# Turning each attention head's normalised output with Vector-engine block transposes in SBUF instead of TensorE transposes through PSUM bank 6

A Trainium2 kernel in raw Bass, reviewed for correctness before it was run.

## The reference

~~~python
import math
import jax, jax.numpy as jnp
from jax import lax
import numpy as np
D_MODEL = 2048
BATCH = 1
SEQ = 256
DEPTH = 1
CHUNK = 64
Q_BLOCK = 128
MIX_WIDTH = D_MODEL
DIFF_HEADS = 4
DIFF_QK_DIM = 128
DIFF_V_DIM = 2 * DIFF_QK_DIM
DIFF_WIDTH = DIFF_HEADS * DIFF_V_DIM
GMLP_CHUNK = 128
GMLP_GROUPS = 8
GMLP_GROUP_DIM = 128
GMLP_WIDTH = GMLP_GROUPS * GMLP_GROUP_DIM
IN_DIM = 3 * DIFF_HEADS * 2 * DIFF_QK_DIM // 2 * 2 // 2 * 1 + 0
IN_DIM = 2 * (DIFF_HEADS * 2 * DIFF_QK_DIM) + DIFF_WIDTH + 2 * GMLP_WIDTH
NUM_BUCKETS = 32
MAX_DISTANCE = 128
FFN_HIDDEN = ((8 * D_MODEL // 3 + 255) // 256) * 256
PLE_DIM = 256
EPS = 1e-6
NEG_INF = -1e30
def rms_norm(x, g):
    x32 = x.astype(jnp.float32)
    y = x32 * lax.rsqrt(jnp.mean(x32 * x32, axis=-1, keepdims=True) + EPS)
    return (y * g.astype(jnp.float32)).astype(x.dtype)
def layer_norm(x, g, b):
    x32 = x.astype(jnp.float32)
    mu = jnp.mean(x32, axis=-1, keepdims=True)
    xc = x32 - mu
    y = xc * lax.rsqrt(jnp.mean(xc * xc, axis=-1, keepdims=True) + EPS)
    return (y * g.astype(jnp.float32) + b.astype(jnp.float32)).astype(x.dtype)
def t5_bucket(rel):
    half = NUM_BUCKETS // 2
    max_exact = half // 2
    ret = jnp.where(rel > 0, half, 0)
    n = jnp.abs(rel)
    nf = jnp.maximum(n, 1).astype(jnp.float32)
    large = max_exact + (jnp.log(nf / max_exact) / math.log(MAX_DISTANCE / max_exact)
                         * (half - max_exact)).astype(jnp.int32)
    large = jnp.minimum(large, half - 1)
    return ret + jnp.where(n < max_exact, n, large)
def diff_attention(q, k, v, lam, rel_bias):
    seq = q.shape[1]
    scale = DIFF_QK_DIM ** -0.5
    outs = []
    for blk in range(seq // Q_BLOCK):
        q0, q1 = blk * Q_BLOCK, (blk + 1) * Q_BLOCK
        qb, kb, vb = q[:, q0:q1], k[:, :q1], v[:, :q1]
        qpos = jnp.arange(q0, q1, dtype=jnp.int32)
        kpos = jnp.arange(q1, dtype=jnp.int32)
        logits = jnp.einsum('bqhmd,bkhmd->bhmqk', qb, kb).astype(jnp.float32) * scale
        bias = rel_bias[t5_bucket(kpos[None, :] - qpos[:, None])]
        bias = jnp.transpose(bias, (2, 0, 1)).astype(jnp.float32)
        mask = (kpos[None, :] // CHUNK) <= (qpos[:, None] // CHUNK)
        logits = jnp.where(mask, logits + bias[None, :, None], NEG_INF)
        probs = jax.nn.softmax(logits, axis=-1)
        attn = probs[:, :, 0] - lam * probs[:, :, 1]
        outs.append(jnp.einsum('bhqk,bkhe->bqhe', attn.astype(v.dtype), vb))
    return jnp.concatenate(outs, axis=1)
def gmlp_spatial_gate(u, vg, ln_g, ln_b, ws, bs):
    bsz, seq, _ = u.shape
    nb = seq // GMLP_CHUNK
    vn = layer_norm(vg, ln_g, ln_b).reshape(bsz, nb, GMLP_CHUNK, GMLP_GROUPS, GMLP_GROUP_DIM)
    pos = jnp.arange(GMLP_CHUNK)
    mask = (pos[None, :] // CHUNK) <= (pos[:, None] // CHUNK)
    ws_m = jnp.where(mask[None], ws, jnp.zeros_like(ws))
    s = jnp.einsum('gij,bnjgc->bnigc', ws_m, vn) + jnp.transpose(bs)[None, None, :, :, None]
    out = u.reshape(bsz, nb, GMLP_CHUNK, GMLP_GROUPS, GMLP_GROUP_DIM) * s
    return out.reshape(bsz, seq, GMLP_WIDTH)
def first_inputs(seed: int = 0) -> dict:
    key = jax.random.key(seed)
    ks = jax.random.split(key, 24)
    f32 = jnp.float32
    nrm = lambda k, shape, s: jax.random.normal(k, shape, f32) * s
    gain = lambda k, shape: 1.0 + 0.05 * jax.random.normal(k, shape, f32)
    return {
        "x": jax.random.normal(ks[0], (BATCH, SEQ, D_MODEL), f32),
        "p": jax.random.normal(ks[1], (DEPTH, BATCH, SEQ, PLE_DIM), f32),
        "w_in": nrm(ks[2], (DEPTH, D_MODEL, IN_DIM), D_MODEL ** -0.5),
        "w_out": nrm(ks[3], (DEPTH, MIX_WIDTH, D_MODEL), MIX_WIDTH ** -0.5),
        "attn_norm_g": gain(ks[4], (DEPTH, D_MODEL)),
        "ffn_norm_g": gain(ks[5], (DEPTH, D_MODEL)),
        "final_norm_g": gain(ks[6], (D_MODEL,)),
        "lambda_q1": nrm(ks[7], (DEPTH, DIFF_QK_DIM), 0.1),
        "lambda_k1": nrm(ks[8], (DEPTH, DIFF_QK_DIM), 0.1),
        "lambda_q2": nrm(ks[9], (DEPTH, DIFF_QK_DIM), 0.1),
        "lambda_k2": nrm(ks[10], (DEPTH, DIFF_QK_DIM), 0.1),
        "subln_g": gain(ks[11], (DEPTH, DIFF_V_DIM)),
        "rel_bias": nrm(ks[12], (NUM_BUCKETS, DIFF_HEADS), 0.2),
        "gmlp_ln_g": gain(ks[13], (DEPTH, GMLP_WIDTH)),
        "gmlp_ln_b": nrm(ks[14], (DEPTH, GMLP_WIDTH), 0.02),
        "gmlp_ws": nrm(ks[15], (DEPTH, GMLP_GROUPS, GMLP_CHUNK, GMLP_CHUNK), GMLP_CHUNK ** -0.5),
        "gmlp_b": gain(ks[16], (DEPTH, GMLP_GROUPS, GMLP_CHUNK)),
        "ffn_w1": nrm(ks[17], (DEPTH, D_MODEL, FFN_HIDDEN), D_MODEL ** -0.5),
        "ffn_w3": nrm(ks[18], (DEPTH, D_MODEL, FFN_HIDDEN), D_MODEL ** -0.5),
        "ffn_w2": nrm(ks[19], (DEPTH, FFN_HIDDEN, D_MODEL), FFN_HIDDEN ** -0.5),
        "pl_w_up": nrm(ks[20], (DEPTH, PLE_DIM, D_MODEL), PLE_DIM ** -0.5),
        "pl_w_gate": nrm(ks[21], (DEPTH, D_MODEL, D_MODEL), D_MODEL ** -0.5),
    }
def first_block(x, p, w_in, w_out, attn_norm_g, ffn_norm_g, final_norm_g,
              lambda_q1, lambda_k1, lambda_q2, lambda_k2, subln_g, rel_bias,
              gmlp_ln_g, gmlp_ln_b, gmlp_ws, gmlp_b, ffn_w1, ffn_w3, ffn_w2,
              pl_w_up, pl_w_gate):
    bsz, seq, _ = x.shape
    qk_cols = DIFF_HEADS * 2 * DIFF_QK_DIM
    splits = [qk_cols, 2 * qk_cols, 2 * qk_cols + DIFF_WIDTH,
              2 * qk_cols + DIFF_WIDTH + GMLP_WIDTH]
    h = x
    for i in range(DEPTH):
        a = rms_norm(h, attn_norm_g[i])
        z = a @ w_in[i]
        zq, zk, zv, zu, zg = jnp.split(z, splits, axis=-1)
        q = zq.reshape(bsz, seq, DIFF_HEADS, 2, DIFF_QK_DIM)
        k = zk.reshape(bsz, seq, DIFF_HEADS, 2, DIFF_QK_DIM)
        v = zv.reshape(bsz, seq, DIFF_HEADS, DIFF_V_DIM)
        lam_init = 0.8 - 0.6 * math.exp(-0.3 * i)
        lam = (jnp.exp(jnp.sum(lambda_q1[i].astype(jnp.float32) * lambda_k1[i].astype(jnp.float32)))
               - jnp.exp(jnp.sum(lambda_q2[i].astype(jnp.float32) * lambda_k2[i].astype(jnp.float32)))
               + lam_init)
        o_diff = diff_attention(q, k, v, lam, rel_bias)
        o_diff = rms_norm(o_diff, subln_g[i]) * (1.0 - lam_init)
        o_diff = o_diff.reshape(bsz, seq, DIFF_WIDTH)
        o_gmlp = gmlp_spatial_gate(jax.nn.gelu(zu), jax.nn.gelu(zg),
                                   gmlp_ln_g[i], gmlp_ln_b[i], gmlp_ws[i], gmlp_b[i])
        mixed = jnp.concatenate([o_diff.astype(h.dtype), o_gmlp.astype(h.dtype)], axis=-1)
        h = h + mixed @ w_out[i]
        f = rms_norm(h, ffn_norm_g[i])
        h = h + (jax.nn.silu(f @ ffn_w1[i]) * (f @ ffn_w3[i])) @ ffn_w2[i]
        h = h + (p[i] @ pl_w_up[i]) * jax.nn.sigmoid(h @ pl_w_gate[i])
    return rms_norm(h, final_norm_g)
N_META = 16
POOL_WIDTH = D_MODEL
POOL_WINDOWS = (2, 4, 8, 16)
N_POOL_GROUPS = len(POOL_WINDOWS)
POOL_GROUP = POOL_WIDTH // N_POOL_GROUPS
CONV_WIDTH = D_MODEL
CONV_K = 3
N_BRANCHES = 2
FFN_HIDDEN_2 = ((8 * D_MODEL // 3 + 255) // 256) * 256
IN_PROJ_WIDTH = POOL_WIDTH + 3 * CONV_WIDTH + N_BRANCHES * D_MODEL
def rms_norm_2(x, g):
    xf = x.astype(jnp.float32)
    y = xf * lax.rsqrt(jnp.mean(xf * xf, axis=-1, keepdims=True) + EPS)
    return (y * g.astype(jnp.float32)).astype(x.dtype)
def causal_multiscale_pool(u):
    b, l, _ = u.shape
    ug = u.reshape(b, l, N_POOL_GROUPS, POOL_GROUP).astype(jnp.float32)
    c = jnp.concatenate([jnp.zeros((b, 1, N_POOL_GROUPS, POOL_GROUP), jnp.float32),
                         jnp.cumsum(ug, axis=1)], axis=1)
    t1 = jnp.arange(1, l + 1, dtype=jnp.float32)
    outs = []
    for gi, w in enumerate(POOL_WINDOWS):
        cg = c[:, :, gi]
        c_lag = jnp.pad(cg, ((0, 0), (w - 1, 0), (0, 0)))[:, :l]
        win_sum = cg[:, 1:] - c_lag
        count = jnp.minimum(t1, jnp.float32(w))[None, :, None]
        outs.append(win_sum / count - ug[:, :, gi])
    return jnp.stack(outs, axis=2).astype(u.dtype)
def causal_depthwise_conv(v, w):
    l = v.shape[1]
    vp = jnp.pad(v, ((0, 0), (CONV_K - 1, 0), (0, 0)))
    return sum(w[k][None, None, :] * vp[:, k:k + l] for k in range(CONV_K))
def second_inputs(seed: int = 0) -> dict:
    key = jax.random.key(seed)
    ks = jax.random.split(key, 16)
    f32 = jnp.float32
    nrm = lambda k, shape, scale: jax.random.normal(k, shape, f32) * scale
    return {
        "x": nrm(ks[0], (BATCH, SEQ, D_MODEL), 1.0),
        "meta_tokens": nrm(ks[1], (N_META, D_MODEL), 1.0),
        "norm_mix_g": 1.0 + nrm(ks[2], (D_MODEL,), 0.02),
        "w_in": nrm(ks[3], (D_MODEL, IN_PROJ_WIDTH), D_MODEL ** -0.5),
        "b_gate": nrm(ks[4], (N_BRANCHES * D_MODEL,), 0.02),
        "pool_w": nrm(ks[5], (N_POOL_GROUPS, POOL_GROUP, POOL_GROUP), POOL_GROUP ** -0.5),
        "pool_scale": 1.0 + nrm(ks[6], (POOL_WIDTH,), 0.02),
        "conv_w": nrm(ks[7], (CONV_K, CONV_WIDTH), CONV_K ** -0.5),
        "conv_out_w": nrm(ks[8], (CONV_WIDTH, D_MODEL), CONV_WIDTH ** -0.5),
        "w_o": nrm(ks[9], (D_MODEL, D_MODEL), D_MODEL ** -0.5),
        "norm_ffn_g": 1.0 + nrm(ks[10], (D_MODEL,), 0.02),
        "w_gate_up": nrm(ks[11], (D_MODEL, 2 * FFN_HIDDEN_2), D_MODEL ** -0.5),
        "w_down": nrm(ks[12], (FFN_HIDDEN_2, D_MODEL), FFN_HIDDEN_2 ** -0.5),
        "norm_final_g": 1.0 + nrm(ks[13], (D_MODEL,), 0.02),
    }
def second_block(x, meta_tokens, norm_mix_g, w_in, b_gate, pool_w, pool_scale, conv_w,
              conv_out_w, w_o, norm_ffn_g, w_gate_up, w_down, norm_final_g):
    b = x.shape[0]
    meta = jnp.broadcast_to(meta_tokens[None].astype(x.dtype), (b, N_META, D_MODEL))
    h = jnp.concatenate([meta, x], axis=1)
    splits = np.cumsum([POOL_WIDTH, CONV_WIDTH, CONV_WIDTH, CONV_WIDTH, D_MODEL]).tolist()
    for _ in range(DEPTH):
        hn = rms_norm_2(h, norm_mix_g)
        proj = hn @ w_in
        u, gb_in, gc_in, v_in, ga_lin, gbr_lin = jnp.split(proj, splits, axis=-1)
        pooled = causal_multiscale_pool(u)
        y_a = jnp.einsum("blgc,gcd->blgd", pooled, pool_w).reshape(b, -1, POOL_WIDTH)
        y_a = y_a * pool_scale
        y_b = (gb_in * causal_depthwise_conv(gc_in * v_in, conv_w)) @ conv_out_w
        gates = jax.nn.sigmoid(jnp.concatenate([ga_lin, gbr_lin], axis=-1) + b_gate)
        g_a, g_b = jnp.split(gates, 2, axis=-1)
        h = h + (g_a * y_a + g_b * y_b) @ w_o
        hn = rms_norm_2(h, norm_ffn_g)
        gate, up = jnp.split(hn @ w_gate_up, 2, axis=-1)
        h = h + (jax.nn.silu(gate) * up) @ w_down
    out = rms_norm_2(h, norm_final_g)
    return out[:, N_META:]
def setup_inputs(seed=0):
    out = dict(first_inputs(seed))
    for name, value in second_inputs(seed + 1).items():
        if name != "x":
            out[name + "_2"] = value
    return out
def reference(
    x, p, w_in, w_out, attn_norm_g, ffn_norm_g, final_norm_g, lambda_q1, lambda_k1, lambda_q2,
    lambda_k2, subln_g, rel_bias, gmlp_ln_g, gmlp_ln_b, gmlp_ws, gmlp_b, ffn_w1, ffn_w3, ffn_w2,
    pl_w_up, pl_w_gate, meta_tokens_2, norm_mix_g_2, w_in_2, b_gate_2, pool_w_2, pool_scale_2,
    conv_w_2, conv_out_w_2, w_o_2, norm_ffn_g_2, w_gate_up_2, w_down_2, norm_final_g_2,
):
    x = first_block(
        x, p, w_in, w_out, attn_norm_g, ffn_norm_g, final_norm_g, lambda_q1, lambda_k1,
        lambda_q2, lambda_k2, subln_g, rel_bias, gmlp_ln_g, gmlp_ln_b, gmlp_ws, gmlp_b, ffn_w1,
        ffn_w3, ffn_w2, pl_w_up, pl_w_gate,
    )
    return second_block(
        x, meta_tokens_2, norm_mix_g_2, w_in_2, b_gate_2, pool_w_2, pool_scale_2, conv_w_2,
        conv_out_w_2, w_o_2, norm_ffn_g_2, w_gate_up_2, w_down_2, norm_final_g_2,
    )
_drawn_inputs = setup_inputs
def setup_inputs(seed=0):
    import zlib
    import numpy as np
    out = dict(_drawn_inputs(seed))
    spreads = {}
    factors = {'lambda_k1': 2.957,
     'lambda_q2': 2.884,
     'gmlp_ln_b': 7.168,
     'norm_mix_g_2': 2.977,
     'b_gate_2': 8.0,
     'pool_scale_2': 30.933,
     'norm_ffn_g_2': 14.984,
     'norm_final_g_2': 7.719}
    for name, (base, spread) in spreads.items():
        noise = np.random.default_rng([zlib.crc32(name.encode()), seed]).standard_normal(out[name].shape)
        drawn = base * np.exp(spread * noise) if base else spread * noise
        out[name] = __import__('jax').numpy.asarray(drawn.astype(out[name].dtype))
    for name, factor in factors.items():
        out[name] = (out[name] * factor).astype(out[name].dtype)
    return out
~~~

## The kernel before

This version passed the check below.

Parts that the change does not touch are left out, as marked.

~~~python
import math
from contextlib import ExitStack
import numpy as np
import concourse.bass as bass
from concourse import mybir
ALU = mybir.AluOpType
ACT = mybir.ActivationFunctionType
AXX = mybir.AxisListType.X
F32 = mybir.dt.float32
F32R = mybir.dt.float32r
P = 128
D = 2048
T = 256
META = 16
TM = META + T
KT = D // P
GC = 512
MT = GC // P
HID = 5632
HEADS = 4
CHUNK = 64
EPS = 1e-6
QSCALE = 128 ** -0.5
LAM_INIT = 0.8 - 0.6 * math.exp(-0.3 * 0)
NEG = -1e30
LINE = 512
WINDOWS = (2, 4, 8, 16)
WIDEST_FIRST = (3, 2, 1, 0)
VT0 = META - 2
BROW = 576
TOKEN_AT = 16
LOW_AT = 320
TV = TM - VT0
META_RUNS = ((VT0, META), (12, VT0), (8, 12), (0, 8))
RAWS = 4
RING = 4
AHEAD = 3
DVE_COLS = ((0, 256), (256, 768), (768, 1280))
ACT_COLS = ((1280, 1664), (1664, 2048))
# ... lines 40 to 42 left out
X_BANK = (2, 3, 4, 5, 6, 7, 2, 3)
BAND = P + T
# ... lines 45 to 105 left out
PER = {
    "res_ffn": (2, 0, 2, 1), "part": (0, 0, 0, 0), "gate": (0, 0, 1, 0), "up": (0, 1, 1, 1),
    "plgate": (5, 2, 4, 1), "ga": (0, 0, 1, 0), "gbr": (0, 0, 1, 0), "cv": (1, 0, 0, 0),
    "cg": (5, 0, 0, 0), "cb": (0, 1, 1, 1), "cout": (0, 1, 1, 1), "res_ffn2": (3, 0, 2, 1),
    "tpart": (0, 0, 0, 0),
}
MORE = {"res_ffn": 2, "res_ffn2": 2, "part": 1, "res_gate": 1, "gate": 1, "up": 1, "plgate": 3, "ga": 2, "gbr": 1,
        "cg": 1, "cb": 1, "cout": 1, "u2": 2, "cv": 0}
SIDE = {
    ("v", 0): ["keep_x0"], ("v", 1): ["turn_x2"], ("v", 2): ["keep_x1"], ("v", 3): ["turn_x3"], ("v", 4): ["squares0", "keep_x2"],
    ("v", 5): ["squares1", "keep_x3"], ("v", 6): ["squares2"], ("v", 7): ["squares3"], ("v", 8): ["token_rstd"],
    ("v", 9): ["copy_relb", "first_v"], ("v", 10): ["row_rstd"], ("v", 11): ["lines", "row_out"], ("v", 12): ["line_out", "turn_ws"],
    ("v", 13): ["ws_out"], ("v", 15): ["read_bias"], ("qk", 1): ["lambda"], ("qk", 2): ["ws_sums"], ("qk", 3): ["ws_turn0"],
    ("qk", 4): ["ws_turn1"], ("qk", 5): ["ws_turn2"], ("qk", 6): ["mask_bias"], ("qk", 7): ["ws_turn3"], ("qk", 10): ["read_sums"], ("out", 9): ["meta_squares"],
    ("g", 3): ["ws_bias"], ("u", 10): ["spatial0"], ("u", 12): ["spatial1"],
    ("u", 15): ["gate_mix1", "settle"], ("out", 3): ["turn_p"], ("out", 7): ["settle"],
    ("f1_up0", 6): ["first_ffn_rstd"], ("f1_up0", 7): ["settle"],
    ("plup", 2): ["last_residual"], ("plup", 3): ["split_meta"], ("ga", 6): ["double_rstd"], ("ga", 7): ["settle"],
    ("f2_up0", 6): ["ffn_rstd"], ("f2_up0", 7): ["settle"], ("f2_up0", 11): ["load_final_gain"],
}
EACH_TURN = {("f2_up0", 1): 0, ("f2_up0", 4): 1, ("f2_up0", 9): 2, ("f2_up0", 12): 3}
for _head in range(HEADS):
    for _step, _at in (("scores", 0), ("turn", 4), ("pv", 6), ("head_norm", 7), ("turn_out", 10)):
        _n = 1 + 6 * _head + _at
        SIDE.setdefault(("g", _n) if _n < 16 else ("u", _n - 16), []).append((_step, _head))
SIDE[("u", 0)] = ["norm_stats"]
SIDE[("u", 1)].append("norm_root")
SIDE[("u", 5)] = ["norm_scale"]
SIDE.setdefault(("u", 14), []).append("gate_mix0")
EVERY_TURN = {("f2_up1", 0): (0, 248), ("f2_up2", 0): (0, 248), ("conv", 16): (0, P), ("conv", 40): (0, P)}
FIRST_TURN = {("f1_up0", 8): (0, P), ("f1_up0", 9): (1, P), ("f1_up0", 10): (2, P), ("pool", 0): (0, P), ("pool", 1): (1, P),
              ("u", 2): (0, P), ("u", 4): (0, P), ("u", 8): (0, P), ("u", 11): (0, P),
              ("f2_up0", 8): (0, P), ("ga", 8): (0, P), ("conv", 17): (1, P), ("conv", 41): (1, P)}
def steps_of(seg, at, t):
    first = FIRST_TURN.get((seg.name, at)) if t == 0 else None
    return first or EVERY_TURN.get((seg.name, at))
class Tally:
    def __init__(self, sem):
        self.sem, self.n, self.turn, self.per = sem, 0, None, 0
    def mark(self, ins):
        ins.then_inc(self.sem, 1)
        self.n += 1
    def skip(self, k=1):
        self.n += k
    def now(self):
        return self.n if self.turn is None else self.turn * self.per + self.n
def turns_of(eng, seg, tallies, run, lead=0):
    per = [sum(PER.get(kind, (0,) * 4)[i] for kind in seg.kinds) for i in range(4)]
# ... lines 154 to 159 left out
    elif left > 1:
        start = {i: t.n for i, t in tallies.items()}
        with eng.Fori(whole, seg.turns) as turn:
            for i, t in tallies.items():
                t.turn, t.per, t.n = turn, per[i], start[i] - whole * per[i]
            run(turn, None)
        for i, t in tallies.items():
            moved = t.n - (start[i] - whole * per[i])
            assert moved == per[i], (seg.name, seg.kinds, i, moved, per[i])
            t.turn, t.n = None, start[i] + left * per[i]
def bass_two_blocks(nc, ins, out):
    SEGS, TOTAL = schedule()
    with ExitStack() as ctx:
        def sem(name):
            return ctx.enter_context(nc.semaphore(name))
        def sb(name, shape, dt=F32):
            return ctx.enter_context(nc.sbuf_tensor(name, shape, dt))
        def overlay(**shapes):
            with ExitStack() as own:
                return [own.enter_context(nc.sbuf_tensor(n, s[0], s[1])) if isinstance(s, tuple) else
                        own.enter_context(nc.sbuf_tensor(n, s, F32)) for n, s in shapes.items()]
# ... lines 181 to 185 left out
        A = sb("A", [P, KT, 2 * T], F32R)
        line, _, = overlay(line=[P, LINE], pad_line=[P, 1])
        _, qk = overlay(pad_qk=[P, 8 * BROW], qk=[P, 16, T])
        _, xtok = overlay(pad_x=[P, 8 * BROW], xtok=[P, 2, D])
        B = sb("B", [P, KT, BROW], F32R)
        h = sb("h", [P, KT, T])
        pb_copy = sb("pb_copy", [P, MT, T])
        work = sb("work", [P, MT, T])
        ident = sb("ident", [P, P])
        ones = sb("ones", [P, P])
        r_row = sb("r_row", [P, TM])
        vec2 = sb("vec2", [P, V2N])
        vec1 = sb("vec1", [P, V1K])
        small = sb("small", [P, 64])
        r_fin = sb("r_fin", [P, T])
        sumsq = sb("sumsq", [P, 2, T])
        ln_stats = sb("ln_stats", [P, 24])
        metaT = sb("metaT", [P, KT, META])
        p_in = sb("p_in", [P, 2, T])
        V, U, Gt, bias, wsT, bs_row, probs, probsT = overlay(
            V=[P, 2, 1024], U=[P, 8, T], Gt=[P, 2, 1024], bias=[P, HEADS, T], wsT=[P, 8, P], bs_row=[P, 8, P],
            probs=[P, 2, 3 * P], probsT=[P, 3 * P])
        o_head = work[:, 0:2, :]
        _, relb_in, meta_in, vin1, vin2, relb, onehot, lamv, rb = overlay(
            v_skip=[P, 2048 - 8], relb_in=[32, HEADS], meta_in=[P, 2 * P], vin1=[V1N, P], vin2=[V2N, P], relb=[32, HEADS, 32],
            onehot=[32, LINE], lamv=[P, 4, P], rb=[P, 2, P])
        _, ws_in = overlay(ws_skip=[P, 2 * 1024 + 2048 + 2048 + 1024 + 1024 + 1024], ws_in=[P, 8, P])
        silu_s, UP, _, PT = overlay(silu_s=[P, MT, T], UP=[P, KT, T], pad_pt=[P, 32], PT=([P, 2, 2 * T], F32R))
        G1, G2 = overlay(G1=[P, KT, T], G2=[P, KT, T])
        _, win_a, win_b, win_c = overlay(g1_a=[P, KT * T], win_a=[P, MT, TM], win_b=[P, MT, TM], win_c=[P, MT, TM])
        _, cvv, cvg, cvo = overlay(g1_b=[P, KT * T], cvv=[P, MT, TV], cvg=[P, MT, TV], cvo=[P, MT, T])
        _, HT, gfin_row = overlay(silu_b=[P, MT * T], HT=[P, 2, D], gfin_row=[P, D])
        sb("arena", [P, 10368])
        ps = ctx.enter_context(nc.psum_tensor("ps", [P, 8, 512], F32))
        row_sums = nc.dram_tensor("gate_row_sums", [8, P], F32, kind="Internal").ap()
        skew = nc.dram_tensor("skewed_lines", [HEADS, P, LINE + 1], F32, kind="Internal").ap()
        raw_landed = [sem(f"raw_landed{i}") for i in range(RAWS)]
        hi_ready, lo_ready, pieces_used = sem("hi_ready"), sem("lo_ready"), sem("pieces_used")
        psum_free = sem("psum_free")
        act_ready = sem("act_ready")
        v_step, s_step = sem("v_step"), sem("s_step")
        to_act, to_dve = sem("to_act"), sem("to_dve")
        v_to_pe, s_to_pe, pe_done = sem("v_to_pe"), sem("s_to_pe"), sem("pe_done")
        consts_set, gain_landed = sem("consts_set"), sem("attn_gain_landed")
# ... lines 230 to 243 left out
        NTABLES = 19
# ... lines 245 to 254 left out
        R = r_row[:, META:TM]
        B_high, B_low = B[:, :, 0:T], B[:, :, LOW_AT:LOW_AT + T]
        A_parts, B_parts = (A[:, :, 0:T], A[:, :, T:2 * T]), (B_high, B_low)
        token_parts = B[:, :, TOKEN_AT:TOKEN_AT + T], B[:, :, TOKEN_AT + T:TOKEN_AT + 2 * T]
        meta_low = tiny[:, 0, 0:MT * META].rearrange("p (k t) -> p k t", k=MT)
        V8 = V[:, :, :].rearrange("p a (k t) -> p (a k) t", t=T)
        o_sq = tiny[:, :, 0:T]
        p_turned = work[:, 0:2, :]
        ws_total = ln_stats[:, 0:8]
        ln_cols = r_fin[:, 0:V1N - V1K]
        r_tok = small[:, 0:2]
        @block.sync
        def _(sp):
# ... lines 268 to 275 left out
            for seg in SEGS:
                def run(turn, t):
                    done = 0
                    for name, row, col, step in seg.loads if seg.name != "plup" else seg.loads[::2]:
# ... lines 280 to 306 left out
        PLUP = next(s for s in SEGS if s.name == "plup")
        QK = next(s for s in SEGS if s.name == "qk")
# ... lines 309 to 314 left out
        def _(pool):
            pool.memset(ident[:, :], 0.0).then_inc(consts_set, 1)
            pool.memset(ones[:, :], 1.0).then_inc(consts_set, 1)
            pool.wait_ge(consts_set, 2)
# ... lines 319 to 352 left out
            small_loads(3)
        def first_tile(seg, turn, g):
            if seg.kinds == ["gate", "up"]:
                return turn * MT
# ... lines 357 to 361 left out
        def walk(eng, tallies, split, evacuate, side, each_turn, last):
            at = {"split": AHEAD}
            for seg in SEGS:
                def run(turn, t):
# ... lines 366 to 372 left out
                    for g, kind in enumerate(seg.kinds):
                        G = turn * len(seg.kinds) + seg.g0 + g
# ... lines 375 to 400 left out
        def _(act):
# ... lines 402 to 408 left out
            def split(n, slot):
# ... lines 410 to 416 left out
                act.activation(hi[:, slot % RING], raw[:, raw_slot, 2 * (slot % 2):2 * (slot % 2) + 2, :],
                               ACT.Copy).then_inc(hi_ready, 1)
            def turn_landed(n, slot):
                s = slot % (2 * RAWS)
# ... lines 421 to 521 left out
            def rsqrt_start(var, mid, r):
# ... lines 523 to 525 left out
                own.mark(act.activation(mid, var, ACT.Ln))
                wait(own)
                given.mark(act.activation(r, mid, ACT.Exp, scale=-0.5))
            def side(step, G, more):
# ... lines 530 to 536 left out
                elif step in ("squares0", "squares1", "squares2", "squares3"):
                    c = int(step[-1])
                    a, b = c // 2, c % 2
                    own.mark(act.activation(pb_copy[:, :, :], xtok[:, a, b * 1024:(b + 1) * 1024].rearrange("p (k t) -> p k t", k=4),
                                            ACT.Square, accum_out=small[:, 2 + c:3 + c]))
                    wait(own)
                elif step == "token_rstd":
                    more()
# ... lines 545 to 550 left out
                elif step == "line_out":
                    wait(pe_out)
                    pe_in.mark(act.activation(line[:, 0:BAND], ps[:, 7, 0:BAND], ACT.Copy))
                    wait(pe_in)
                    act.dma_start(skew[:, :, :].rearrange("h (r i) c -> (h r) i c", i=4)[:, :, 0:BAND],
                                  line[:, 0:BAND].unsqueeze(1).to_broadcast([P, 4, BAND])).then_inc(skew_written, 16)
# ... lines 557 to 595 left out
                elif step == "settle":
                    pass
                elif step == "turn_p":
                    asked.skip()
                    wait(asked)
                    given.mark(act.activation(PT[:, :, 0:T], p_turned, ACT.Copy))
                elif step == "split_meta":
                    asked.skip()
                    wait(asked)
                    for a, b, hi_at, _ in meta_runs(META):
                        last = act.activation(B[:, :, hi_at:hi_at + b - a], metaT[:, :, a:b], ACT.Copy)
                    given.mark(last)
                elif step == "first_ffn_rstd":
# ... lines 609 to 620 left out
                else:
                    name, hd = step
                    if name == "scores":
                        pe_out.skip()
                        more()
                        log_exp_tables()
                        asked.skip()
                        wait(asked)
                        for blk, (a, b) in enumerate(((0, P), (P, 3 * P))):
                            for m in range(2):
                                c = 2 * blk + m
                                last = act.activation(probs[:, m, a:b], probs[:, m, a:b], ACT.Exp,
                                                      bias=small[:, 12 + c:13 + c], accum_out=small[:, 16 + c:17 + c])
                        given.mark(last)
                    elif name == "turn":
                        pe_out.skip()
                        wait(pe_out)
                        pe_in.mark(act.activation(probsT[:, :], ps[:, 2, 0:3 * P], ACT.Copy))
                    elif name == "pv":
                        pe_out.skip()
                        wait(pe_out)
                        for a in range(2):
                            last = act.activation(o_sq[:, a, :], ps[:, 7, a * T:(a + 1) * T], ACT.Square,
                                                  accum_out=small[:, 26 + a:27 + a])
                        given.mark(last)
                    elif name == "head_norm":
                        more()
                        rsqrt_start(small[:, 60:62], small[:, 62:64], small[:, 28:30])
                    elif name == "turn_out":
                        pe_out.skip()
                        wait(pe_out)
                        for i in range(2):
                            last = act.activation(B_high[:, 2 * hd + i, :], ps[:, 6, i * T:(i + 1) * T], ACT.Copy, scale=small[:, 20 + i:21 + i])
                        given.mark(last)
                        if hd % 2:
                            ready.skip()
            def first_piece():
                pe_out.skip()
                wait(pe_out)
                act.wait_ge(first_raw, 16)
                for kk in range(2):
                    if kk:
                        act.wait_ge(first_x_low, 1)
                    given.mark(high_parts(A_parts, kk, lambda i: ps[:, X_BANK[0], kk * T:(kk + 1) * T].unsqueeze(1), "attn", 1))
                    act.activation(hi[:, 0, kk, :], raw[:, 0, kk, :], ACT.Copy).then_inc(hi_ready if kk else first_hi, 1)
            def high_x(u):
                pe_out.skip()
                wait(pe_out)
                given.mark(high_parts(A_parts, 2 * u, lambda i: ps[:, X_BANK[u], i * T:(i + 1) * T].unsqueeze(1), "attn", 2))
            act.dma_start(vin1[0:KT, :], ins["attn_norm_g"][0].rearrange("(k p) -> k p", p=P)).then_inc(gain_landed, 16)
            log_exp_tables()
            act.wait_ge(consts_set, 2)
            own.mark(act.activation(small[:, 57:58], ones[:, 0:1], ACT.Copy))
            pe_out.skip()
            asked.skip()
# ... lines 676 to 684 left out
            def last():
                b0 = 4 * ((SEGS[-1].g0 + MT - 1) % 2)
                for a in range(2):
# ... lines 688 to 696 left out
                    act.wait_ge(to_dve, given.now())
                    own.mark(act.activation(small[:, 52 + a:53 + a], small[:, 43 + 4 * a:44 + 4 * a], ACT.Ln, scale=1.0 / D,
                                            bias=small[:, 38 + a:39 + a]))
                    wait(own)
                    given.mark(act.activation(r_tok[:, a:a + 1], small[:, 52 + a:53 + a], ACT.Exp, scale=-0.5))
                    asked.skip()
                    wait(asked)
                    for c, e in ACT_COLS:
                        own.mark(act.activation(HT[:, a, c:e], HT[:, a, c:e], ACT.Copy, scale=r_tok[:, a:a + 1]))
                    for i, (c, e) in enumerate(ACT_COLS):
                        act.wait_ge(s_step, own.now() - len(ACT_COLS) + i + 1)
                        act.dma_start(out[0, a * P:(a + 1) * P, c:e], HT[:, a, c:e]).then_inc(stored, 16)
            walk(act, {1: asked, 2: given, 3: ready}, split, evacuate, side, lambda quarter, turn: None, last)
        @block.vector
        def _(dve):
# ... lines 712 to 715 left out
            def step(ins):
                own.mark(ins)
                wait(own)
            def hand(ins):
                asked.mark(ins)
            def split(n, slot):
# ... lines 722 to 911 left out
            def finish_split(to, k):
                given.skip()
                wait(given)
                ready.mark(dve.tensor_tensor(some(to[1], k, 4, 0, T), work[:, :, :], some(to[0], k, 4, 0, T), ALU.subtract))
            def rsqrt(var, mid, r, src, scale, meanwhile=lambda: None):
                hand(dve.tensor_scalar(var, src, scale, EPS, ALU.mult, ALU.add))
                dve.wait_ge(to_act, asked.now())
# ... lines 919 to 922 left out
            def newton(var, mid, r):
                step(dve.tensor_tensor(mid, r, r, ALU.mult))
                step(dve.scalar_tensor_tensor(out=mid, in0=mid, scalar=-0.5, in1=var, op0=ALU.mult, op1=ALU.mult))
                return dve.scalar_tensor_tensor(out=r, in0=mid, scalar=1.5, in1=r, op0=ALU.add, op1=ALU.mult)
            def turn_h(quarter, turn):
                rows = slice(32 * quarter, 32 * quarter + 32)
                by_k = HT[:, :, :].rearrange("p a (k c) -> p k a c", c=P)
# ... lines 930 to 933 left out
            def side(what, G, more):
# ... lines 935 to 967 left out
                elif what == "row_out":
                    dve.wait_ge(pe_done, pe_out.now() - 1)
                    pe_in.mark(dve.tensor_copy(R, ps[:, 3, 0:T]))
                    wait(pe_in)
                elif what == "read_bias":
                    pass
# ... lines 974 to 978 left out
                elif what == "ws_out":
# ... lines 980 to 983 left out
                    pe_in.mark(dve.tensor_copy(metaT[:, :, :].rearrange("p (c i) t -> p c i t", i=2),
                                                 ps[:, 6, 0:KT * META].rearrange("p (i c t) -> p c i t", i=2, c=8)))
                    wait(pe_in)
                elif what == "meta_squares":
                    step(dve.tensor_tensor(tiny[:, 0, 0:KT * META], metaT[:, :, :].rearrange("p k t -> p (k t)"),
# ... lines 989 to 1054 left out
                elif what in ("gate_mix0", "gate_mix1"):
                    c = int(what[-1])
                    wait(pe_in)
                    wait(given)
                    x = V8[:, 4 * c:4 * c + 4, :]
# ... lines 1060 to 1086 left out
                elif what == "first_ffn_rstd":
# ... lines 1088 to 1090 left out
                    step(rsqrt(tiny[:, 0, :], tiny[:, 1, :], r_row[:, :], ps[:, b, 0:TM], 1.0 / D,
                               lambda: pe_in.mark(dve.memset(sumsq[:, :, :], 0.0))))
                    wait(pe_in)
                elif what == "ffn_rstd":
                    b = 4 * ((G + 1) % 2)
                    pe_out.skip()
                    wait(pe_out)
                    step(rsqrt(tiny[:, 0, 0:T], tiny[:, 1, 0:T], R, ps[:, b, 0:T], 1.0 / D,
                               lambda: pe_in.mark(dve.memset(sumsq[:, :, :], 0.0))))
                    wait(pe_in)
                elif what == "double_rstd":
                    b = 4 * ((G + 1) % 2)
                    pe_out.skip()
                    wait(pe_out)
                    step(rsqrt(tiny[:, 0, 0:T], tiny[:, 1, 0:T], r_fin[:, :], ps[:, b, 0:T], 1.0 / D,
                               lambda: pe_in.mark(dve.tensor_copy(sumsq[:, 1, :], ps[:, b, T:2 * T]))))
                    wait(pe_in)
                    step(dve.tensor_tensor(tiny[:, 0, 0:T], r_fin[:, :], r_fin[:, :], ALU.mult))
                    step(dve.tensor_tensor(tiny[:, 1, 0:T], tiny[:, 0, 0:T], sumsq[:, 1, :], ALU.mult))
# ... lines 1110 to 1112 left out
                elif what == "load_final_gain":
                    pass
                else:
                    name, hd = what
                    if name == "scores":
                        pe_out.skip()
                        wait(pe_out)
                        for m in range(2):
                            dve.scalar_tensor_tensor(out=probs[:, m, 0:P], in0=ps[:, 2 + m, 0:P], scalar=QSCALE,
                                                     in1=bias[:, hd, P:2 * P], op0=ALU.mult, op1=ALU.add)
                            last = dve.scalar_tensor_tensor(out=probs[:, m, P:3 * P], in0=ps[:, 2 + m, P:3 * P], scalar=QSCALE,
                                                            in1=bias[:, hd, :], op0=ALU.mult, op1=ALU.add)
                        step(last)
                        dve.tensor_reduce(small[:, 12:14], probs[:, :, 0:P], AXX, ALU.max, negate=True)
                        hand(dve.tensor_reduce(small[:, 14:16], probs[:, :, P:3 * P], AXX, ALU.max, negate=True))
                        more()
                        given.skip()
                        wait(given)
                        step(dve.reciprocal(small[:, 22:26], small[:, 16:20]))
                        step(dve.tensor_scalar(small[:, 52:56], small[:, 22:26], small[:, 11:12], None, ALU.mult))
                        for blk, (a, b) in enumerate(((0, P), (P, 3 * P))):
                            last = dve.tensor_scalar(probs[:, 1, a:b], probs[:, 1, a:b], small[:, 53 + 2 * blk:54 + 2 * blk], None,
                                                     ALU.mult)
                        step(last)
                        for blk, (a, b) in enumerate(((0, P), (P, 3 * P))):
                            last = dve.scalar_tensor_tensor(out=probs[:, 0, a:b], in0=probs[:, 0, a:b],
                                                            scalar=small[:, 22 + 2 * blk:23 + 2 * blk], in1=probs[:, 1, a:b],
                                                            op0=ALU.mult, op1=ALU.add)
                        pe_in.mark(last)
                    elif name == "turn":
                        pe_out.skip()
                    elif name == "pv":
                        pe_out.skip()
                        given.skip()
                    elif name == "head_norm":
                        wait(given)
                        step(rsqrt(small[:, 60:62], small[:, 62:64], small[:, 28:30], small[:, 26:28], 1.0 / 256, more))
                        for a in range(2):
                            last = dve.tensor_scalar(o_head[:, a, :], ps[:, 7, a * T:(a + 1) * T], small[:, 28 + a:29 + a], None, ALU.mult)
                        pe_in.mark(last)
                    elif name == "turn_out":
                        pe_out.skip()
                        given.skip()
                        wait(given)
                        for i in range(2):
                            last = dve.scalar_tensor_tensor(out=B_low[:, 2 * hd + i, :], in0=ps[:, 6, i * T:(i + 1) * T],
                                                            scalar=small[:, 20 + i:21 + i], in1=B_high[:, 2 * hd + i, :],
                                                            op0=ALU.mult, op1=ALU.subtract)
                        if hd % 2:
                            ready.mark(last)
                        else:
                            step(last)
            def first_piece():
                for kk in range(2):
                    given.skip()
                    wait(given)
                    low_parts(A_parts, kk, lambda i: ps[:, X_BANK[0], kk * T:(kk + 1) * T].unsqueeze(1), "attn", 1).then_inc(first_x_low, 1)
                    dve.wait_ge(hi_ready if kk else first_hi, 1)
                    dve.tensor_tensor(lo[:, 0, kk, :], raw[:, 0, kk, :], hi[:, 0, kk, :], ALU.subtract).then_inc(lo_ready if kk else first_lo, 1)
            def low_x(u):
                given.skip()
                wait(given)
                return low_parts(A_parts, 2 * u, lambda i: ps[:, X_BANK[u], i * T:(i + 1) * T].unsqueeze(1), "attn", 2)
            dve.memset(sumsq[:, :, :], 0.0)
            pe_out.skip()
            wait(pe_out)
            hand(dve.tensor_copy(vec1[:, 0:KT], ps[:, 1, 0:KT]))
            dve.wait_ge(to_act, asked.now())
            pe_out.skip(4)
# ... lines 1182 to 1187 left out
            def last():
# ... lines 1189 to 1195 left out
                for a in range(2):
                    x = HT[:, a, D - GC:D]
                    total = x
                    if a == 0:
                        dve.wait_ge(half_done, 1)
                        hand(dve.tensor_tensor(x, x, ps[:, b0, :], ALU.add))
                    else:
                        total = ps[:, b0 + 1, :]
                    given.skip()
                    wait(given)
                    r = r_tok[:, a:a + 1]
                    own.mark(dve.scalar_tensor_tensor(out=small[:, 36 + a:37 + a], in0=small[:, 43 + 4 * a:44 + 4 * a], scalar=-0.5 / D,
                                                      in1=small[:, 60 + a:61 + a], op0=ALU.mult, op1=ALU.add))
                    own.mark(dve.tensor_tensor(x, total, gfin_row[:, D - GC:D], ALU.mult))
                    given.skip()
                    wait(given)
                    wait(own)
                    step(dve.scalar_tensor_tensor(out=small[:, 62 + a:63 + a], in0=r, scalar=small[:, 36 + a:37 + a], in1=r,
                                                  op0=ALU.mult, op1=ALU.mult))
# ... lines 1215 to 1220 left out
        def _(pe):
# ... lines 1222 to 1250 left out
            def highs(seg, g, j, slot, b0, n, steps):
                buf, layout, _ = seg.reads
                X = activations(buf, layout)
# ... lines 1254 to 1264 left out
            def lows(seg, g, j, slot, b0, n):
                buf, layout, _ = seg.reads
                X = activations(buf, layout)
# ... lines 1268 to 1275 left out
            def piece(seg, g, j, slot, b0, n, steps=None):
                buf, layout, _ = seg.reads
                X = activations(buf, layout)
# ... lines 1279 to 1326 left out
            def side(seg, what, G):
# ... lines 1328 to 1345 left out
                elif what == "row_rstd":
                    wait(v_in)
                    pe.wait_ge(x_kept, 4)
                    for a in range(2):
                        last = pe.matmul(ps[:, 3, a * P:(a + 1) * P], rb[:, a, :], ident[:, :], start=True, stop=True)
                    done.mark(last)
                elif what == "turn_ws":
                    wait(v_in)
                    pe.wait_ge(tables_landed, 16 * NTABLES)
                    pe.transpose(ps[:, 6, T:T + V1N], vin1[:, :], ident[0:V1N, 0:V1N])
# ... lines 1356 to 1366 left out
                elif what in ("norm_stats", "norm_root", "norm_scale"):
                    pass
                elif what in ("spatial0", "spatial1"):
                    c = int(what[-1])
                    if c:
                        wait(v_in)
                    else:
                        pe.wait_ge(gmlp_normed, 1)
                    for g in range(4):
                        for n in range(2):
                            gg = 4 * c + g
                            last = pe.matmul(ps[:, 2 + g // 2, ((g % 2) * 2 + n) * P:((g % 2) * 2 + n + 1) * P],
                                             Gt[:, n, gg * P:(gg + 1) * P], wsT[:, gg, :], start=True, stop=True)
                    done.mark(last)
                    v_in.skip()
                elif what == "turn_p":
                    v_in.skip()
                elif what == "settle":
                    wait(v_in)
                    wait(s_in)
                elif what in ("ffn_rstd", "double_rstd"):
# ... lines 1388 to 1390 left out
                    for i in range(1 if what == "ffn_rstd" else 2):
                        last = pe.matmul(ps[:, b, i * T:(i + 1) * T], ones[:, :], sumsq[:, i, :], start=True, stop=True)
                    done.mark(last)
                    v_in.skip()
                elif what == "load_final_gain":
                    pass
                elif isinstance(what, tuple):
                    name, hd = what
                    if name == "scores":
                        if hd == 0:
                            wait(v_in)
                            pe.wait_ge(psum_free, QK.g0 + 4)
                        for m in range(2):
                            q, kk = qk[:, 2 * hd + m, :], qk[:, 8 + 2 * hd + m, :]
                            pe.matmul(ps[:, 2 + m, 0:P], q[:, 0:P], kk[:, 0:P], start=True, stop=True)
                            last = pe.matmul(ps[:, 2 + m, P:3 * P], q[:, P:T], kk[:, 0:T], start=True, stop=True)
                        done.mark(last)
                        v_in.skip()
                    elif name == "turn":
                        wait(v_in)
                        for j in range(3):
                            last = pe.transpose(ps[:, 2, j * P:(j + 1) * P], probs[:, 0, j * P:(j + 1) * P], ident[:, :])
                        done.mark(last)
                    elif name == "pv":
                        s_in.skip()
                        wait(s_in)
                        heads = slice(hd * T, (hd + 1) * T)
                        pe.matmul(ps[:, 7, 0:T], probsT[:, 0:P], V[:, 0, heads], start=True, stop=True)
                        pe.matmul(ps[:, 7, T:2 * T], probsT[:, P:2 * P], V[:, 0, heads], start=True, stop=False)
                        done.mark(pe.matmul(ps[:, 7, T:2 * T], probsT[:, 2 * P:3 * P], V[:, 1, heads], start=False, stop=True))
                    elif name == "head_norm":
                        v_in.skip()
                    elif name == "turn_out":
                        wait(v_in)
                        for e in range(2):
                            for a in range(2):
                                last = pe.transpose(ps[:, 6, e * T + a * P:e * T + (a + 1) * P], o_head[:, a, e * P:(e + 1) * P], ident[:, :])
                        done.mark(last)
            def last_pieces(seg, b0):
                first = seg.pieces - RING
                for a in range(2):
                    if a == 1:
                        pe.wait_ge(residual_added, 1)
                    for j in range(first, seg.pieces):
                        n = TOTAL - seg.pieces + j
                        if a == 0:
                            pe.wait_ge(lo_ready, n + 1)
                        for kk in range(2):
                            k = 2 * j + kk
                            Xh, Xl = (x[:, k, a * P:(a + 1) * P] for x in token_parts)
                            to = ps[:, b0 + a, :]
                            pe.matmul(to, Xh, hi[:, n % RING, kk, :], start=False, stop=False, skip_group_check=True)
                            pe.matmul(to, Xh, lo[:, n % RING, kk, :], start=False, stop=False, skip_group_check=True)
                            last = pe.matmul(to, Xl, hi[:, n % RING, kk, :], start=False, stop=j == seg.pieces - 1 and kk == 1, skip_group_check=True)
                        if a == 1:
                            last.then_inc(pieces_used, 1)
                    if a == 0:
                        last.then_inc(half_done, 1)
            for seg in SEGS:
                def run(turn, t):
                    for g, kind in enumerate(seg.kinds):
                        G = turn * len(seg.kinds) + seg.g0 + g
# ... lines 1453 to 1457 left out
                        if t == 0 and g == 0 and seg.name == "qk":
                            wait(v_in)
                            wait(s_in)
                        at_end = isinstance(G, int) and G == SEGS[-1].g0 + MT - 1
                        for j in range(seg.pieces - RING if at_end else seg.pieces):
                            n = turn * seg.per_turn + seg.p0 + g * seg.pieces + j
                            slot = seg.p0 + g * seg.pieces + j + (t or 0) * seg.per_turn
                            chunk = g if seg.name == "pool" else j // 2
# ... lines 1466 to 1489 left out
_INS = ["x", "p", "w_in", "w_out", "attn_norm_g", "ffn_norm_g", "final_norm_g", "lambda_q1", "lambda_k1", "lambda_q2",
# ... lines 1491 to 1493 left out
def kernel(**inputs):
# ... lines 1495 to 1498 left out
    for name in _INS + ["bucket_onehot"]:
        a = np.ascontiguousarray(inputs[name]) if name in inputs else bucket_onehot()
        arrays[f"in_{name}_dram"] = a
        ins[name] = nc.dram_tensor(f"in_{name}_dram", a.shape, mybir.dt.from_np(a.dtype), kind="ExternalInput").ap()
    out = nc.dram_tensor("out_dram", (1, T, D), F32, kind="ExternalOutput").ap()
# ... lines 1504 to 1507 left out
~~~

## The change

After a head's output is normalised into `o_head`, it must be turned so that features lie on partitions before it is split into `B_high` and `B_low`. The change takes the four TensorE transposes per head off the PE queue and does the turn as sixteen 32×32-block `dve.transpose` calls into `o_turned`, the unused half of `work`. The transposes are spread over two side steps, `turn_o0` and `turn_o1`. A third step, `out_parts`, then lets ACT write the high part and DVE the low part from SBUF.

~~~diff
--- before.py
+++ after.py
@@ -124,9 +124,9 @@
     ("f2_up0", 6): ["ffn_rstd"], ("f2_up0", 7): ["settle"], ("f2_up0", 11): ["load_final_gain"],
 }
 EACH_TURN = {("f2_up0", 1): 0, ("f2_up0", 4): 1, ("f2_up0", 9): 2, ("f2_up0", 12): 3}
 for _head in range(HEADS):
-    for _step, _at in (("scores", 0), ("turn", 4), ("pv", 6), ("head_norm", 7), ("turn_out", 10)):
+    for _step, _at in (("scores", 0), ("turn", 4), ("pv", 6), ("head_norm", 7), ("turn_o0", 8), ("turn_o1", 9), ("out_parts", 10)):
         _n = 1 + 6 * _head + _at
         SIDE.setdefault(("g", _n) if _n < 16 else ("u", _n - 16), []).append((_step, _head))
 SIDE[("u", 0)] = ["norm_stats"]
 SIDE[("u", 1)].append("norm_root")
@@ -204,9 +204,9 @@
         p_in = sb("p_in", [P, 2, T])
         V, U, Gt, bias, wsT, bs_row, probs, probsT = overlay(
             V=[P, 2, 1024], U=[P, 8, T], Gt=[P, 2, 1024], bias=[P, HEADS, T], wsT=[P, 8, P], bs_row=[P, 8, P],
             probs=[P, 2, 3 * P], probsT=[P, 3 * P])
-        o_head = work[:, 0:2, :]
+        o_head, o_turned = work[:, 0:2, :], work[:, 2:4, :]
         _, relb_in, meta_in, vin1, vin2, relb, onehot, lamv, rb = overlay(
             v_skip=[P, 2048 - 8], relb_in=[32, HEADS], meta_in=[P, 2 * P], vin1=[V1N, P], vin2=[V2N, P], relb=[32, HEADS, 32],
             onehot=[32, LINE], lamv=[P, 4, P], rb=[P, 2, P])
         _, ws_in = overlay(ws_skip=[P, 2 * 1024 + 2048 + 2048 + 1024 + 1024 + 1024], ws_in=[P, 8, P])
@@ -645,13 +645,15 @@
                         given.mark(last)
                     elif name == "head_norm":
                         more()
                         rsqrt_start(small[:, 60:62], small[:, 62:64], small[:, 28:30])
-                    elif name == "turn_out":
-                        pe_out.skip()
-                        wait(pe_out)
+                    elif name in ("turn_o0", "turn_o1"):
+                        pass
+                    elif name == "out_parts":
+                        asked.skip()
+                        wait(asked)
                         for i in range(2):
-                            last = act.activation(B_high[:, 2 * hd + i, :], ps[:, 6, i * T:(i + 1) * T], ACT.Copy, scale=small[:, 20 + i:21 + i])
+                            last = act.activation(B_high[:, 2 * hd + i, :], o_turned[:, i, :], ACT.Copy, scale=small[:, 20 + i:21 + i])
                         given.mark(last)
                         if hd % 2:
                             ready.skip()
             def first_piece():
@@ -1148,15 +1150,23 @@
                         wait(given)
                         step(rsqrt(small[:, 60:62], small[:, 62:64], small[:, 28:30], small[:, 26:28], 1.0 / 256, more))
                         for a in range(2):
                             last = dve.tensor_scalar(o_head[:, a, :], ps[:, 7, a * T:(a + 1) * T], small[:, 28 + a:29 + a], None, ALU.mult)
-                        pe_in.mark(last)
-                    elif name == "turn_out":
-                        pe_out.skip()
+                        own.mark(last)
+                        wait(own)
+                    elif name in ("turn_o0", "turn_o1"):
+                        by_e = o_turned.rearrange("p e (a c) -> p e a c", c=P)
+                        for q in range(4)[:2] if name == "turn_o0" else range(4)[2:]:
+                            for r in range(4):
+                                x = o_head[32 * q:32 * q + 32, :, :].rearrange("p a (e c) -> p e a c", c=P)
+                                last = dve.transpose(by_e[32 * r:32 * r + 32, :, :, 32 * q:32 * q + 32], x[:, :, :, 32 * r:32 * r + 32])
+                        if name == "turn_o1":
+                            hand(last)
+                    elif name == "out_parts":
                         given.skip()
                         wait(given)
                         for i in range(2):
-                            last = dve.scalar_tensor_tensor(out=B_low[:, 2 * hd + i, :], in0=ps[:, 6, i * T:(i + 1) * T],
+                            last = dve.scalar_tensor_tensor(out=B_low[:, 2 * hd + i, :], in0=o_turned[:, i, :],
                                                             scalar=small[:, 20 + i:21 + i], in1=B_high[:, 2 * hd + i, :],
                                                             op0=ALU.mult, op1=ALU.subtract)
                         if hd % 2:
                             ready.mark(last)
@@ -1417,16 +1427,10 @@
                         heads = slice(hd * T, (hd + 1) * T)
                         pe.matmul(ps[:, 7, 0:T], probsT[:, 0:P], V[:, 0, heads], start=True, stop=True)
                         pe.matmul(ps[:, 7, T:2 * T], probsT[:, P:2 * P], V[:, 0, heads], start=True, stop=False)
                         done.mark(pe.matmul(ps[:, 7, T:2 * T], probsT[:, 2 * P:3 * P], V[:, 1, heads], start=False, stop=True))
-                    elif name == "head_norm":
-                        v_in.skip()
-                    elif name == "turn_out":
-                        wait(v_in)
-                        for e in range(2):
-                            for a in range(2):
-                                last = pe.transpose(ps[:, 6, e * T + a * P:e * T + (a + 1) * P], o_head[:, a, e * P:(e + 1) * P], ident[:, :])
-                        done.mark(last)
+                    elif name in ("head_norm", "turn_o0", "turn_o1", "out_parts"):
+                        pass
             def last_pieces(seg, b0):
                 first = seg.pieces - RING
                 for a in range(2):
                     if a == 1:
~~~

## The check

The check is the build for the chip, then a run in the instruction-level simulator with its race detector on. The run must end, and the outputs must be finite and agree with the reference within bounds. The ways it can end:

A. it passes
B. a data race: two accesses to the same memory (SBUF, PSUM or DRAM) that nothing orders, a PSUM bank conflict among them
C. a semaphore race: a wait that different increments can meet, or an increment or clear that is not ordered with a wait and can change what the wait sees
D. deadlock or hang: instructions wait on each other for ever, whether the build finds the cycle, the simulator stops, or the run times out
E. NaN or inf turns up in an output or on the way
F. wrong values: finite, but they differ from the reference by more than the check allows
G. a read of memory that was never written or still holds another tile's data, or an access out of bounds
H. the build refuses the kernel: no space, an operand or instruction that the hardware rules do not allow, or a check of the builder such as low-precision accumulation
I. the chip stops the program with an error

## The review, before the run

**Schedule placement (least trusted).** The loop places steps at `_n = 1 + 6 * _head + _at`, with slots from 16 up going to `("u", _n - 16)`. The new offsets 8 and 9 give:

- head 0: `turn_o0` g9, `turn_o1` g10, `out_parts` g11
- head 1: g15, n=16 → u0, n=17 → u1
- head 2: n=21 → u5, n=22 → u6, n=23 → u7
- head 3: u11, u12, u13

Directly after the loop stand `SIDE[("u", 0)] = ["norm_stats"]` and `SIDE[("u", 5)] = ["norm_scale"]`. These are assignments, not appends. The old offsets (0, 4, 6, 7, 10) never landed on u0 or u5. The new ones do, so `("turn_o1", 1)` and `("turn_o0", 2)` are erased from the table that every engine walks. u1, u10, u12 and u14 use append or `setdefault` and keep their entries.

**Consequence for head 1, counting `to_act`.** From g7 on, the visible attention steps on DVE hand: scores(1) at g7, head_norm(0) at g8, turn_o1(0) at g10, scores(2) at g13, head_norm(1) at g14. The hand of turn_o1(1) at u0 no longer exists. ACT counts the same five, then reaches `out_parts` of head 1 at u1 and runs `asked.skip()` and `wait(asked)`. It therefore asks for one increment more than DVE has made.

At u1 DVE also enters `out_parts` and runs `given.skip()` and `wait(given)`, which only ACT's `given.mark(last)` after its own wait can meet. ACT waits for DVE and DVE waits for ACT. `norm_root` comes behind `out_parts` in the u1 list, so a hand made there could not rescue the wait.

If hidden code in `norm_stats` handed early, ACT could pass once on the wrong increment. The missing count would then stop the next `rsqrt` exchange, where DVE hands once and waits for ACT. PE and the loads stall behind these two engines.

If the count were repaired alone, head 1 would keep head 0's columns for q=2,3. Head 2 would keep head 1's for q=0,1. Those would be wrong values, but the run does not get that far.

**Transpose indices: safe.** `by_e[32r.., e, a, 32q..]` receives `x[32q.., e, a, 32r..]`, so `o_turned[32r+j, e, 128a+32q+i] = o_head[32q+i, a, 128e+32r+j]`. That is what the four PE transposes produced. The Trainium skill's VectorE page says the DVE transposes 32×32 blocks only, and every block here is 32×32. The input is one SBUF tensor, so no two-input quadrant rule applies.

**`o_head` read after write: safe.** `own.mark(last); wait(own)` stands between `head_norm` and the transposes.

**`o_turned` on head 0: safe.** `hand(last)` at g10 orders DVE's writes before ACT's read at g11. DVE waits `given` before reading `B_high`, and `step(last)` closes the even head. Head 1's rewrite at g15 follows that.

**PSUM bank 7: safe for heads 0 to 1.** PE no longer waits for `head_norm`. However, pv(1) at g13 waits on ACT's turn(1) mark at g11, which follows `out_parts(0)` in that slot's list. `out_parts(0)` waits for DVE's hand at g10, which is after the bank-7 read at g8.

**PE tallies: balanced.** The `pe_in` mark and PE's `v_in.skip()` for `head_norm` are both gone. PE's `done.mark` and both `pe_out.skip()` calls of `turn_out` are gone together.

**`work[:, 2:4, :]`.** The visible later users are `finish_split` and `p_turned`. `p_turned` covers only `work[:, 0:2]` and runs in the out segment. The evacuation code of g and u is not shown, which leaves a small risk of an earlier race.

**Numerics and dtypes.** These are fp32 copies with the same scale columns `small[:, 20:22]`, so nothing changes.

Chances: A 2%, B 3%, C 1%, D 88%, E 0.5%, F 3%, G 0.5%, H 2%, I 0%.

Forecast: D.

## The result

The version deadlocked.

~~~text
DeadlockException: Deadlock detected!
simulate(): machine quiescent with 42 timeline(s) still parked — deadlock:
  core 0 I-10853: parked on DeviceAcquire { device: Engine { engine: PE, component: WAIT_STAGE }, role: OTHER, parts: DeviceParts { mask: 65535, mode: 0 } }
  core 0 I-10853: parked on SemWait { wait: SyncWait { sync_type: semaphore, id: 105, ant_name: Some("lo_ready"), wait_mode: sem_ge_imm, wait_value: Some(70), wait_reg: None }, receive_overhead_ns: 29 }
  core 0 I-10854: parked on DeviceAcquire { device: Engine { engine: PE, component: WAIT_STAGE }, role: OTHER, parts: DeviceParts { mask: 65535, mode: 0 } }
  core 0 I-10855: parked on DeviceAcquire { device: Engine { engine: PE, component: WAIT_STAGE }, role: OTHER, parts: DeviceParts { mask: 65535, mode: 0 } }
  core 0 I-10856: parked on DeviceAcquire { device: Engine { engine: PE, component: WAIT_STAGE }, role: OTHER, parts: DeviceParts { mask: 65535, mode: 0 } }
  core 0 I-10857: parked on DeviceAcquire { device: Engine { engine: PE, component: WAIT_STAGE }, role: OTHER, parts: DeviceParts { mask: 65535, mode: 0 } }
  core 0 I-10858: parked on DeviceAcquire { device: Engine { engine: PE, component: WAIT_STAGE }, role: OTHER, parts: DeviceParts { mask: 65535, mode: 0 } }
  core 0 I-10859: parked on DeviceAcquire { device: Engine { engine: PE, component: WAIT_STAGE }, role: OTHER, parts: DeviceParts { mask: 65535, mode: 0 } }
  core 0 I-10860: parked on DeviceAcquire { device: Engine { engine: PE, component: WAIT_STAGE }, role: OTHER, parts: DeviceParts { mask: 65535, mode: 0 } }
  core 0 I-1087
~~~

## The repair

A later version passed the same check. Against the failing version:

~~~diff
--- before.py
+++ after.py
@@ -122,21 +122,21 @@
     ("f1_up0", 6): ["first_ffn_rstd"], ("f1_up0", 7): ["settle"],
     ("plup", 2): ["last_residual"], ("plup", 3): ["split_meta"], ("ga", 6): ["double_rstd"], ("ga", 7): ["settle"],
     ("f2_up0", 6): ["ffn_rstd"], ("f2_up0", 7): ["settle"], ("f2_up0", 11): ["load_final_gain"],
 }
 EACH_TURN = {("f2_up0", 1): 0, ("f2_up0", 4): 1, ("f2_up0", 9): 2, ("f2_up0", 12): 3}
 for _head in range(HEADS):
     for _step, _at in (("scores", 0), ("turn", 4), ("pv", 6), ("head_norm", 7), ("turn_o0", 8), ("turn_o1", 9), ("out_parts", 10)):
         _n = 1 + 6 * _head + _at
         SIDE.setdefault(("g", _n) if _n < 16 else ("u", _n - 16), []).append((_step, _head))
-SIDE[("u", 0)] = ["norm_stats"]
+SIDE[("u", 0)].append("norm_stats")
 SIDE[("u", 1)].append("norm_root")
-SIDE[("u", 5)] = ["norm_scale"]
+SIDE[("u", 5)].append("norm_scale")
 SIDE.setdefault(("u", 14), []).append("gate_mix0")
 EVERY_TURN = {("f2_up1", 0): (0, 248), ("f2_up2", 0): (0, 248), ("conv", 16): (0, P), ("conv", 40): (0, P)}
 FIRST_TURN = {("f1_up0", 8): (0, P), ("f1_up0", 9): (1, P), ("f1_up0", 10): (2, P), ("pool", 0): (0, P), ("pool", 1): (1, P),
               ("u", 2): (0, P), ("u", 4): (0, P), ("u", 8): (0, P), ("u", 11): (0, P),
               ("f2_up0", 8): (0, P), ("ga", 8): (0, P), ("conv", 17): (1, P), ("conv", 41): (1, P)}
 def steps_of(seg, at, t):
     first = FIRST_TURN.get((seg.name, at)) if t == 0 else None
     return first or EVERY_TURN.get((seg.name, at))
 class Tally:
~~~

## Why

**The cause.** Two assignments became destructive when the step offsets changed. The loop places a step at `_n = 1 + 6 * _head + _at`. The old offsets 0, 4, 6, 7 and 10 never give `_n` = 16 or 21. The new offset 9 with head 1 gives 16, which is u0. The new offset 8 with head 2 gives 21, which is u5.

After the loop, `SIDE[("u", 0)] = ["norm_stats"]` and `SIDE[("u", 5)] = ["norm_scale"]` replace those lists. `("turn_o1", 1)` and `("turn_o0", 2)` vanish for every engine.

**The missing count.** Of the three new steps, only `turn_o1` has `hand(last)`. Head 1 therefore loses the increment of the `asked` tally that its turn should make. ACT still runs `asked.skip()` and `wait(asked)` in `out_parts` of head 1 (`_n` = 17, u1). From there on ACT expects one increment more than DVE makes.

**Where it stops, in code order.** The u1 list is `("out_parts", 1)`, `("turn", 2)`, `"norm_root"`. If no other hand arrives, ACT waits in `out_parts` of head 1. DVE waits in the same step for ACT's `given.mark(last)`, which stands behind ACT's wait.

If a hand in left-out code that ACT counts only later arrives before that wait, for example from `norm_stats` at u0, ACT takes it for the missing one. ACT then passes `out_parts` and `turn`, and runs short at the next exchange. `norm_root` is the nearest candidate.

**The message.** PE is parked on `lo_ready` ≥ 70. `last_pieces` waits `lo_ready` for `n + 1`, so by that pattern this is piece 69. The kernel takes two k-tiles per piece, so 16 k-tiles give 8 pieces per 512 columns. The v and qk columns total 3072, which is 48 pieces, and g adds 16. If the segments run in that order, u starts at 64 and piece 69 is u5.

With `AHEAD = 3`, DVE would split piece 69 at u2. On that count DVE stopped at u1 or early in u2.

In PE's program `pv` of head 2 (u3) comes before piece 69. It waits for ACT's `turn` mark at u1, which stands behind `out_parts` of head 1. PE got past it, so on this numbering ACT had left `out_parts`. That favours the second branch, with a stop in `norm_root` or close to it.

**The repair.** `SIDE[("u", 0)].append("norm_stats")` keeps `turn_o1` of head 1, and with it the lost increment and the lost half of the turn. By the counts, this line is the one that removes the deadlock (not run alone).

`SIDE[("u", 5)].append("norm_scale")` keeps `turn_o0` of head 2. That step hands nothing, so no count depends on it. Without it, head 2 would read head 1's columns for q = 0 and 1, which gives wrong values (not run alone). Nothing else in the repair differs.

**Not settled.** `schedule()`, most of `walk` and the ACT and DVE code of `norm_stats` and `norm_root` are left out, and only part of the 42 parked timelines is printed. The exact pair of waits that closed the cycle is an inference. The lost increment is not.

## On a chip

A chip would hang too: the increment is absent from the instruction streams, so ACT's waits on that semaphore cannot all be met. The Trainium skill's "Debugging Trainium Hangs" page lists unsatisfiable semaphore waits among the causes of kernel hangs. No chip run is shown.

## The review in hindsight

The review was right. The deciding step was to compute `_n` for each new offset and compare the results with the plain assignments below the loop: "so `("turn_o1", 1)` and `("turn_o0", 2)` are erased". It then found that one of the two steps carried a hand that ACT still counts on.

One likely flaw is the place of the stop. The review put it first in `out_parts` of head 1 and gave the early hand from `norm_stats` only as a fallback. Its slot map listed just the last three steps of each head, so it did not show that `("turn", 2)` also stands at u1, behind `out_parts`, nor that PE's `pv` of head 2 at u3 needs its mark. PE stopped at `lo_ready` ≥ 70, which on the inferred numbering lies past u3, so the fallback fits better. The DVE lines that would have shown it are left out, and the letter is the same either way.

## What to carry to other kernels

When a change adds entries to a step table that a formula fills, compute every slot it now reaches and look for later assignments to the same keys, because an assignment harmless under the old offsets can delete a step without any error. Then ask what semaphore increment each deleted step carried. A lost increment may be covered for a while by an unrelated one on the same semaphore, so the hang can appear at a later wait and on another engine than the one where the step is missing.
